# A change to a kernel

A Trainium2 kernel in raw Bass. Each change is traced through the code before it is run; then its result is given, and at the end why.

## The inputs

From the reference program:

~~~python
D_MODEL = 1024
BATCH = 1
SEQ = 512
DEPTH = 1
CHUNK = 64
Q_BLOCK = 128
CONV_DIM = D_MODEL // 2
CONV_WIDTH = 3
N_HEADS = 8
NOPE_DIM = 64
ROPE_DIM = 32
V_DIM = 64
Q_LORA = 384
KV_LORA = 256
ROPE_THETA = 10000.0
D_FF = 2816
PLE_DIM = 256
EPS = 1e-6
QK_DIM = NOPE_DIM + ROPE_DIM
SPLIT_SIZES = (CONV_DIM, CONV_DIM, CONV_DIM, Q_LORA, KV_LORA, ROPE_DIM, D_MODEL, D_MODEL)
N_IN = CONV_DIM * 3 + Q_LORA + KV_LORA + ROPE_DIM + 2 * D_MODEL
DEPTH_2 = 2
N_MIXERS = 3
EXPAND = 2
D_INNER = EXPAND * D_MODEL
GLA_HEADS = 4
GLA_DK = D_MODEL // GLA_HEADS
GLA_DV = D_INNER // GLA_HEADS
GLA_RANK = 16
GLA_GATE_NORM = 16.0
GLA_CHUNK = 64
DSA_HEADS = 16
DSA_HEAD_DIM = D_INNER // DSA_HEADS
IDX_HEADS = 8
IDX_DIM = 64
TOPK_MAX = 256
ATTN_SCALE = DSA_HEAD_DIM ** -0.5
INDEX_SCALE = (IDX_HEADS ** -0.5) * (IDX_DIM ** -0.5)
CONV_WIDTH_2 = 31
ROPE_THETA_2 = 500000.0
DSA_ROT_DIM = DSA_HEAD_DIM // 4
IDX_ROT_DIM = IDX_DIM // 4
ALPHA = (2 * DEPTH_2) ** 0.25
NORM_EPS = 1e-5
def setup_inputs(seed=0):
    out = dict(first_inputs(seed))
    for name, value in second_inputs(seed + 1).items():
        if name != "x":
            out[name + "_2"] = value
    return out
def setup_inputs(seed=0):
    import zlib
    import numpy as np
    out = dict(_drawn_inputs(seed))
    spreads = {}
    factors = {'g_q_lat': 8.0,
     'g_kv_lat': 7.359,
     'b_ffn_conv': 7.149,
     'gla_b_a_2': 7.194,
     'gla_gn_g_2': 8.0}
    for name, (base, spread) in spreads.items():
        noise = np.random.default_rng([zlib.crc32(name.encode()), seed]).standard_normal(out[name].shape)
        drawn = base * np.exp(spread * noise) if base else spread * noise
        out[name] = __import__('jax').numpy.asarray(drawn.astype(out[name].dtype))
    for name, factor in factors.items():
        out[name] = (out[name] * factor).astype(out[name].dtype)
    return out
~~~

## The kernel

This version passes the check below. Parts that the changes do not touch are left out, as marked.

~~~python
import numpy as np
from contextlib import ExitStack
import concourse.bass as bass
from concourse import mybir
F32 = mybir.dt.float32
F32R = mybir.dt.float32r
I32 = mybir.dt.int32
U32 = mybir.dt.uint32
ACT = mybir.ActivationFunctionType
ALU = mybir.AluOpType
P = 128
T = 512
QT = T // P
D = 1024
KD = D // P
# ... lines 16 to 20 left out
JF = DFF // P
# ... lines 22 to 27 left out
GH, GDK, GDV, GRANK = 4, 256, 512, 16
GATE_NORM = 16.0
CHUNK = 64
# ... lines 31 to 53 left out
SLOTS = 2
# ... lines 55 to 72 left out
GLA_BLOCKS = (GDV // P - 1,) + tuple(range(GDV // P - 1))
# ... lines 74 to 125 left out
class Steps:
    def __init__(self, sem, names, n=1):
        self.sem, self.names, self.n = sem, names, n
# ... lines 129 to 132 left out
    def at(self, name, i=0):
        return i * self.per + (self.credit + self.names.index(name) + 1)
    def done(self, ins, name):
# ... lines 136 to 147 stand in the diff
        def sb(name, shape, dt):
            return ctx.enter_context(nc.sbuf_tensor(name, shape, dt))
# ... lines 150 to 152 left out
        w_hi = sb("w_hi", [P, SLOTS, 8, P], F32R)
        w_lo = sb("w_lo", [P, SLOTS, 8, P], F32R)
# ... lines 155 to 159 left out
        ebuf = eb[:, 0:8, :]
        fbuf = eb[:, 8:16, :]
        r2 = sb("r2", [P, 32 * T], F32R)
        fx = sb("fx", [P, 12, T], F32)
# ... lines 164 to 167 left out
        st = sb("st", [P, 64], F32)
        ps = [ctx.enter_context(nc.psum_tensor(f"bank{b}", [P, T], F32)) for b in range(8)]
        def const(name):
            width = dict(CONST_COLS)[name]
            return cst[:, C0[name]:C0[name] + width]
        def gcol(name, i):
            return gain[:, bass.ds(G0[name] + i, 1)]
        ident, ones = const("ident"), const("ones")[:, 0:P]
        rs, acc, sq = fx[:, 0, :], fx[:, 1, :], fx[:, 2, :]
        def pair(at, n, x=r2):
# ... lines 178 to 199 left out
        at_hi, at_lo = pair(16, 3)
        ga_hi, ga_lo = pair(22, 5)
# ... lines 202 to 217 left out
        INDEX_BANKS = (0, 1, 3, 4, 5, 6)
# ... lines 219 to 232 left out
        krows = (slice(64, 128), slice(0, 64))
        rrows = (slice(0, 32), slice(64, 96))
        orows = (slice(0, 64), slice(64, 128))
        rs_square, conv_a, conv_c, conv_y, conv_b = fx[:, 2, :], fx[:, 1, :], fx[:, 9, :], fx[:, 10, :], fx[:, 11, :]
# ... lines 237 to 242 stand in the diff
            return fx[:, 3 if hh else 10, :]
        landed = [sem(f"landed{r}") for r in range(RAW)]
# ... lines 245 to 256 left out
        S = {}
# ... lines 258 to 260 left out
        M8 = range(KD)
# ... lines 262 to 299 left out
        def res_pairs(first, later):
            return [x for m in range(0, KD, 2) for x in [f"{a}{m + n}" for n in range(2) for a in first] + [f"{later}{m}", f"{later}{m + 1}"]]
        stage("res2", 1, ["e4", "sqrt", "e5", "hi0", "e6", "e7", "hi1", "k0", "k1"] + res_pairs(["hi"], "k")[4:],
              ["rs"] + res_pairs(["sc", "h"], "lo"), ["e4", "sum", "e5", "root", "e6"])
        stage("ple1", 1, ["g0", "g1", "sq0", "g2", "sq1", "g3", "sq2", "sq3"] + [f"{a}{m}" for m in range(4, KD) for a in ("g", "sq")],
              ["e0", "e1", "e2", "v1", "e3", "v2", "v3"] + [f"{a}{m}" for m in range(4, KD - 1) for a in "ev"] + [f"e{KD - 1}"], [])
        stage("res3", 1, ["sqrt"] + res_pairs(["hi"], "t"), ["rs"] + res_pairs(["sc", "h"], "lo"), ["sum", "root"])
        QK = ["q0", "q1", "k0", "k1"]
# ... lines 308 to 356 stand in the diff
            OUT, Y = [f"o{b}" for b in GLA_BLOCKS], [f"y{m}" for m in M8 if m % 2 == 0]
            gla_pe += gla_names(p, *OUT, "osum")
            if first:
                gla_pe += gla_names(n, "A0") + gla_names(p, *Y) + gla_names(n, "A1")
            elif inner:
                gla_pe += gla_names(n, "A0") + gla_names(p, *Y[:4 if n < GH - 1 else 2]) + gla_names(n, "A1")
# ... lines 363 to 390 left out
        for g, (n, first, end, tiles) in enumerate(index_groups()):
# ... lines 392 to 441 left out
        def _(sp):
# ... lines 443 to 468 left out
            def load_index_keys(r):
                keys, weights = U0["idx"] + 2, U0["idx"] + 5
                blocks = raw[:, r, :].rearrange("p (k n) -> p k n", n=P)
                sp.dma_start(blocks[:, :, ID:ID + IH], ins["weights"][weights].rearrange("p (k n) -> p k n", n=P)[:, :, 0:IH]).then_inc(wi_in, 16)
                sp.wait_ge(wi_in, 16)
                sp.dma_start(blocks[:, :, 0:ID], ins["weights"][keys].rearrange("p (k n) -> p k n", n=P)[:, :, 0:ID]).then_inc(landed[r], 16)
# ... lines 475 to 545 left out
        def _(pool):
# ... lines 547 to 551 left out
            def split_half(u, r):
# ... lines 553 to 556 left out
                pool.tensor_scalar(hi, raw[:, r, 0:4 * P], 1.0, 0.0, ALU.mult, ALU.add).then_inc(half_hi, 1)
                pool.wait_ge(half_hi, n)
                pool.tensor_tensor(lo, raw[:, r, 0:4 * P], hi.bitcast(F32), ALU.subtract).then_inc(half_ready, 1)
            def split(u, r, free, w=8 * P, at=0):
# ... lines 561 to 566 left out
                pool.tensor_scalar(hi, raw[:, r, at:w], 1.0, 0.0, ALU.mult, ALU.add).then_inc(hi_ready, 1)
                pool.wait_ge(hi_ready, u + 1)
                pool.tensor_tensor(lo, raw[:, r, at:w], hi.bitcast(F32), ALU.subtract).then_inc(split_ready, 1)
# ... lines 570 to 588 left out
        def _(pe):
            def split_mm(o, ah, al, bh, bl, start, stop, skip=False):
                pe.matmul(o, ah, bh, start=start, stop=False, skip_group_check=skip)
                pe.matmul(o, ah, bl, start=False, stop=False, skip_group_check=skip)
                return pe.matmul(o, al, bh, start=False, stop=stop, skip_group_check=skip)
            def blocks(o, s, kbs, xh, xl, stop=True, start=True):
# ... lines 595 to 598 left out
            def unit(u, parity, bank, xh=op_hi, xl=op_lo):
                pe.wait_ge(split_ready, u + 1)
                blocks(ps[bank][:, :], parity, [(k, k) for k in range(8)], xh, xl).then_inc(unit_done, 1)
# ... lines 602 to 641 left out
            blocks(ps[5][:, :], 0, [(k, k) for k in range(6, KD)], op_hi, op_lo, start=False).then_inc(unit_done, 1)
# ... lines 643 to 651 left out
            blocks(ps[6][:, :], 1, [(k, k) for k in range(6, KD)], op_hi, op_lo, start=False).then_inc(unit_done, 1)
# ... lines 653 to 692 left out
            def mla_key(n):
# ... lines 694 to 696 left out
                blocks(ps[0][:, :], attn_unit(f"h{n}") % 2, [(3 + k, k) for k in range(2)], kvn_hi, kvn_lo).then_inc(unit_done, 1)
# ... lines 698 to 783 left out
            def mix_out(u, s, m):
                pe.wait_ge(split_ready, u + 1)
                blocks(ps[4 * m + 2][:, :], s, [(k, k) for k in range(4)], ya_hi, ya_lo)
                blocks(ps[4 * m + 3][:, :], s, [(4 + k, k) for k in range(4)], ob_hi, ob_lo).then_inc(unit_done, 1)
# ... lines 788 to 816 left out
            blocks(ps[0][:, :], u % 2, late, mix_hi, mix_lo, start=False).then_inc(unit_done, 1)
            blocks(ps[1][:, :], (u + 1) % 2, early[4:] + late, mix_hi, mix_lo, start=False).then_inc(unit_done, 1)
# ... lines 819 to 879 left out
            blocks(ps[4][:, :], u % 2, [(k, k) for k in range(6, KD)], op_hi, op_lo, start=False).then_inc(unit_done, 1)
# ... lines 881 to 908 left out
                pe.wait_ge(up_d.sem, up_d.at("lo", HJ - 2))
# ... lines 910 to 925 left out
                                        pe.wait_ge(up_d.sem, up_d.at("lo", HJ - 1))
# ... lines 927 to 943 left out
                                    pe.wait_ge(up_d.sem, up_d.at("lo", HJ - 1))
# ... lines 945 to 1001 left out
            blocks(ps[4][:, :], (u + 3) % 2, [(k, k) for k in range(KD - 2, KD)], op_hi, op_lo, start=False).then_inc(unit_done, 1)
            res_blockwise(u + 1, res3_a, res3_d, False, range(3, 4))
            pe.wait_ge(d.sem, d.at("w_hi"))
            for m in range(KD):
                if m >= 4:
                    pe.wait_ge(d.sem, d.at(f"mn{m - 4}"))
                mm = pe.matmul(ps[4 + (m + 1) % 4][:, :], w_hi[0:rank_rows, (u + 5) % 2, m], ga_hi[0:rank_rows, 0], start=True, stop=True)
                if m < KD - 1:
# ... lines 1010 to 1019 stand in the diff
                if p == 0:
                    pe.wait_ge(gla_d.sem, gla_d.at(f"mn{4 + (3, 0, 1, 2).index(b)}"))
                    bank = 4 + (b + 2) % 4
                else:
                    bank = b
                    if p < GH - 1:
                        pe.wait_ge(a.sem, a.at(f"{('k0', 'q1', 'k1', 'q0')[b]}c_{p + 1}"))
# ... lines 1027 to 1032 left out
            def gla_values(c, p):
                u = gla_unit(f"v{c}_{p}")
                pe.wait_ge(split_ready, u + 1)
                for t in range(QT):
                    if c == 0:
                        if p:
                            pe.wait_ge(a.sem, a.at(f"{('k0', 'q1', 'k1', 'q0')[t]}c_{p}"))
                        else:
                            pe.wait_ge(gla_d.sem, gla_d.at(QK[t]))
# ... lines 1042 to 1052 left out
            def gla_query_key(x, p):
                b = ("k0", "q1", "k1", "q0").index(x)
                if p == 1 and x == "q0":
                    pe.wait_ge(a.sem, a.at("z1_0"))
                elif p == 1:
                    pe.wait_ge(d.sem, d.at(f"vl{b}_0"))
                elif b < 3:
                    pe.wait_ge(d.sem, d.at(f"y{5 + b}_{p - 2}"))
# ... lines 1061 to 1093 stand in the diff
                pe.wait_ge(d.sem, d.at(f"on3_{p}"))
                z.done(full_sum(7), f"osum_{p}")
            def gla_project(p, first=0, end=KD):
# ... lines 1097 to 1100 left out
                for m in range(first, end):
# ... lines 1102 to 1106 left out
                    bank = (7, 0, 1, 2)[m % 4]
# ... lines 1108 to 1111 left out
                    elif m < 4:
                        if p < GH - 1:
                            pe.wait_ge(d.sem, d.at(f"vl{bank}_{p + 1}"))
                        else:
                            pe.wait_ge(d.sem, d.at(f"y{m + 4}_{p - 1}"))
                    else:
                        pe.wait_ge(yd.sem, yd.at(f"y{m - 4}{name}"))
                        if p == GH - 2:
                            pe.wait_ge(a.sem, a.at(f"osqrt_{p + 1}" if bank == 7 else f"z{bank}_{p + 1}"))
# ... lines 1121 to 1260 left out
            blocks(ps[2][:, :], (u + 6) % 2, [(k, k) for k in range(KD)], x2_hi, x2_lo).then_inc(unit_done, 1)
# ... lines 1262 to 1339 left out
            def dsa_out(pair, c, first=0, end=8):
# ... lines 1341 to 1343 left out
                for b in range(first, end):
                    m, k = b // 4, 4 * c + b % 4
                    bank = (0, 3)[pair % 2] + m
# ... lines 1347 to 1414 left out
        def _(act):
            def hi(steps, name, o, i_):
                steps.done(act.activation(o, i_, ACT.Copy), name)
# ... lines 1418 to 1449 left out
            act.wait_ge(z.sem, z.at("sum"))
# ... lines 1451 to 1482 left out
            def mla_query_in(n):
                if n >= NH:
                    return
                act.wait_ge(z.sem, z.at(f"q_{n}"))
# ... lines 1487 to 1607 left out
            act.wait_ge(z.sem, z.at("sum"))
# ... lines 1609 to 1625 left out
            for half in (0, 1):
                name = f"up{half}"
                a, d, z = enter(act, "act", name)
                def ffn_block(i, banks):
                    for n, x in enumerate("gv"):
# ... lines 1631 to 1634 left out
                        a.done(act.activation(fx[:, 5 + n, :], ps[banks + n][:, :], ACT.Identity, bias=gcol("b_ffn_conv", blk),
                                              scale=gcol("conv_ffn_w", blk + 4 * JF)), f"{x}0")
# ... lines 1637 to 1676 left out
            def res_root(bank):
                act.wait_ge(z.sem, z.at("sum"))
# ... lines 1679 to 1736 left out
            for m in M8:
# ... lines 1738 to 1741 left out
                a.done(act.activation(ebuf[:, m], ps[4 + (m + 1) % 4][:, :], ACT.Abs, bias=gcol("gla_b_a_2", m)), f"ab{m}")
            for some in (range(2), range(2, KD)):
                for m in some:
                    act.wait_ge(a.sem, a.at(f"ab{m}"))
                    a.done(act.activation(ebuf[:, m], ebuf[:, m], ACT.Exp, scale=-1.0), f"ex{m}")
# ... lines 1747 to 1755 stand in the diff
            def gla_copy_out(n, p):
                if p >= GH:
# ... lines 1758 to 1764 stand in the diff
                if p == 0:
                    act.wait_ge(d.sem, d.at("g5_0"))
                else:
# ... lines 1768 to 1813 stand in the diff
                act.wait_ge(unit_done, gla_unit(f"v3_{p}") + 1)
                if p:
                    act.wait_ge(z.sem, z.at(f"o{GLA_BLOCKS[-1]}_{p - 1}"))
# ... lines 1817 to 1826 stand in the diff
                    if n >= 2:
                        act.wait_ge(d.sem, d.at(f"oacc{GLA_BLOCKS[n - 2]}_{p}"))
# ... lines 1829 to 1832 left out
            def gla_gated_high(b, p):
                act.wait_ge(d.sem, d.at(f"oz{b}_{p}"))
                if p == GH - 1:
                    act.wait_ge(z.sem, z.at(f"o{GLA_BLOCKS[-1]}_{p}"))
# ... lines 1837 to 1861 stand in the diff
                if first:
# ... lines 1863 to 1886 stand in the diff
                gla_gated_high(0, p)
# ... lines 1888 to 1891 left out
                gla_gated_high(1, p)
# ... lines 1893 to 1909 stand in the diff
                    if m % 4 < 3:
# ... lines 1911 to 1913 left out
                    hi(a, f"e{m}", ebuf[:, m, :], ps[m % 3][:, :])
# ... lines 1915 to 1975 left out
            for b in range(5):
# ... lines 1977 to 1980 left out
                bank = ps[INDEX_BANKS[b]]
# ... lines 1982 to 2075 left out
        def _(dve):
            def lo(steps, name, o, src, high):
                steps.done(dve.tensor_tensor(o, src, high.bitcast(F32), ALU.subtract), name)
            def mul(steps, name, o, x, y):
                steps.done(dve.tensor_tensor(o, x, y, ALU.mult), name)
            def add(steps, name, o, x, y):
# ... lines 2082 to 2084 left out
            def sync(steps, name, i=0):
                dve.wait_ge(steps.sem, steps.at(name, i))
            def at(tile, i):
                return tile[:, bass.ds(i, 1), :].rearrange("p a t -> p (a t)")
# ... lines 2089 to 2482 left out
            for m in range(0, KD, 2):
                res_sum(m, ebuf, "g_ple_post", ps[5][:, :], last_tile, "t")
                res_sum(m + 1, ebuf, "g_ple_post", ps[5][:, :], last_tile, "t")
                res_low(m, last_tile)
                res_low(m + 1, last_tile)
# ... lines 2488 to 2494 stand in the diff
            s = gla_up_unit % SLOTS
            d.done(dve.tensor_copy(w_hi[32:64, s], w_lo[0:32, s]), "w_lo")
            d.done(dve.tensor_copy(w_hi[64:96, s], w_hi[0:32, s]), "w_hi")
            for m in M8:
                sync(a, f"ab{m}")
                d.done(dve.tensor_scalar(gate_low(m), ps[4 + (m + 1) % 4][:, :], gcol("gla_b_a_2", m), 0.0, ALU.add, ALU.min), f"mn{m}")
# ... lines 2501 to 2509 stand in the diff
                sync(gate_a, f"ln{m}")
                sync(gate_d, f"mn{m}")
                d.done(dve.tensor_tensor(ebuf[:, m], gate_low(m), ebuf[:, m], ALU.subtract), f"g{m}_0")
# ... lines 2513 to 2585 stand in the diff
                    if n:
                        sync(d, f"oacc{GLA_BLOCKS[n - 1]}_{p}")
                    accumulate(d, f"oacc{b}_{p}", n == 0, gsq(n))
            def gla_gated(b, p):
                sync(a, f"z{b}_{p}")
                sync(a, f"osq{b}_{p}")
                stt(d, f"on{b}_{p}", gla_tile(b), h[:, 4 + b], gcol("gla_gn_g_2", p * 4 + b), ps[4 + b][:, :], ALU.mult, ALU.mult)
# ... lines 2593 to 2603 left out
            def gla_add(m, p):
# ... lines 2605 to 2607 left out
                    dve.wait_ge(unit_done, gla_unit(f"y{m // 2}_{p}") + 1)
                add(d, f"y{m}_{p}", fbuf[:, m], fbuf[:, m], ps[(7, 0, 1, 2)[m % 4]][:, :])
# ... lines 2610 to 2652 stand in the diff
                    gla_gated(1, p)
                    gla_gated(2, p)
# ... lines 2655 to 2662 left out
                if not first:
                    gla_gated(2, p)
                gla_normalised(2, p)
                gla_gated_low(1, p)
                gla_gated_low(2, p)
                if first:
# ... lines 2669 to 2702 stand in the diff
                    gla_scans(0, n + 1)
                    gla_add(3, p)
# ... lines 2705 to 2896 left out
            def dsa_mask(q, n):
                sync(z, f"s{q}_{n}")
                bias = fx[:, 3 + q, 0:P * (q + 1)] if q else const("causal")[:, T - P:T]
# ... lines 2900 to 2959 left out
def weight_units(a):
# ... lines 2961 to 2963 left out
        at = 0
# ... lines 2965 to 2973 left out
        for at, c, n in pieces:
# ... lines 2975 to 3014 left out
        first = half * HJ
# ... lines 3016 to 3028 left out
    qk = GH * GDK
# ... lines 3030 to 3073 left out
def constants():
# ... lines 3075 to 3080 left out
    mla, causal = np.zeros((P, T), np.float32), np.zeros((P, T), np.float32)
# ... lines 3082 to 3087 left out
    def frequencies(theta, rot, period):
        half = rot // 2
        inv = (np.float32(1.0) / np.float32(theta) ** (np.arange(half, dtype=np.float32) * np.float32(2.0 / rot))).astype(np.float32)
# ... lines 3091 to 3121 left out
~~~

## The check

Each version is built for the chip and then run in the instruction-level simulator with its race detector on. The run must end, and the outputs must be finite and agree with the reference within bounds. A version can fail by a data race, a semaphore race, a deadlock, NaN or inf, wrong values, a read of memory that it has not written, or a refusal by the build. The simulator fills memory that was never written with NaN and refuses most reads of bytes that still belong to an earlier tile.

## Change 1, to the kernel above

~~~diff
--- before.py
+++ after.py
@@ -136,12 +136,11 @@
         assert self.names[self.next] == name, (self.names[self.next], name)
         self.next = (self.next + 1) % self.per
         ins.then_inc(self.sem, 1)
-def q_span(j):
-    start = sum(T - (P * m + CHUNK) for m in range(j))
-    return start, T - (P * j + CHUNK)
-GLA_BANK = [(5, 0), (6, 0), (6, q_span(1)[1]), (5, q_span(0)[1])]
+GLA_BANK = [(4, 0), (5, 0), (6, 0), (5, T - P)]
+GLA_PIECES = (0, 1, 3, 2)
 GLA_PACK = [sum(T - P * m for m in range(j)) for j in range(QT)]
 GLA_AT = sum(T - P * m for m in range(QT))
+GLA_SET = T + GLA_AT
 def build(nc, ins, out):
     ctx = ExitStack()
     with ctx:
@@ -237,6 +236,20 @@
         GLA_ORDER = (0, 3, 1, 2)
         def gla_gated_out(p):
             return (go_hi, go_lo) if p < GH - 1 else (gv_hi, gv_lo)
+        def gla_gates(b):
+            return fx[:, 3 + b, :]
+        ga_spread = fx[:, 5:12, :].rearrange("p k t -> p (k t)")
+        def gla_key(b):
+            return ga_spread[:, b * GLA_SET:b * GLA_SET + T]
+        def gla_query(b):
+            return ga_spread[:, b * GLA_SET + T:(b + 1) * GLA_SET]
+        key_hi, key_lo = ga_hi[:, 0:2], ga_lo[:, 0:2]
+        query_hi, query_lo = [x[:, 2:5].rearrange("p k t -> p (k t)")[:, 0:GLA_AT] for x in (ga_hi, ga_lo)]
+        weight_hi, weight_lo = [x.rearrange("p k t -> p (k t)")[:, 0:GLA_AT] for x in (at_hi, at_lo)]
+        later_keys = const("reset")[:, 0:P]
+        def gla_product(j):
+            bank, c = GLA_BANK[j]
+            return ps[bank][:, c:c + T - j * P]
         def gla_tile(b):
             return h[:, 4 + b] if b == 3 else ps[4 + b][:, :]
         def dsa_query_tile(hh):
@@ -308,49 +321,44 @@
         rank_rows = 96
         gla_low_unit, gla_up_unit = U0["gla_a"] + 3, U0["gla_a"] + 5
         stage("gla_a", 1, ["ah0", "ah1"] + [f"ab{m}" for m in M8] + ["ex0", "ex1", "ln0", "ln1"] + [f"{a}{m}" for a in ("ex", "ln") for m in range(2, KD)],
-              ["zero_at", "al", "w_lo", "w_hi"] + [f"mn{m}" for m in M8] + QK, [f"a{m}" for m in range(KD - 1)])
+              ["later", "al", "w_lo", "w_hi"] + [f"mn{m}" for m in M8] + QK, [f"a{m}" for m in range(KD - 1)])
         def gla_names(p, *names):
             return [f"{x}_{p}" for x in names if 0 <= p < GH]
-        def gla_keys_act(b, p):
-            return gla_names(p, f"x{b}kt", f"h{b}kt", *[f"x{b}s{j}" for j in range(QT)])
-        def gla_queries_act(b, p):
-            return gla_names(p, f"h{b}ks", *[f"x{b}j{j}" for j in range(QT)])
+        def gla_decays_act(b, p):
+            return gla_names(p, *[f"x{b}k{j}" for j in range(QT)], *[f"x{b}q{j}" for j in range(QT)])
         def gla_scan_dve(b, p):
-            return gla_names(p, f"s64{b}", f"sgl{b}", f"ne{b}", f"po{b}")
+            return gla_names(p, f"sgl{b}", f"ne{b}", f"po{b}")
         def gla_queries_dve(b, p):
-            return gla_names(p, *[f"m{b}j{j}" for j in range(QT)])
+            return gla_names(p, *[f"m{b}q{j}" for j in range(1, QT)], f"l{b}q")
         def gla_gated(p):
             return gla_names(p, *[f"z{b}" for b in GLA_BLOCKS])
         VH, VL = [f"vh{t}" for t in range(QT)], [f"vl{t}" for t in range(QT)]
-        gla_act = (gla_names(0, "x0qt", "h0qt") + gla_keys_act(0, 0) + gla_queries_act(0, 0) + gla_gated(0)
-                   + gla_names(0, "h0qj", "x1qt", "x1kt", *VH, "h1qt") + gla_keys_act(1, 0)[1:] + gla_names(1, "q0c")
-                   + gla_queries_act(1, 0) + gla_names(1, "k0c") + gla_names(0, "h1qj") + gla_names(1, "q1c", "x0qt"))
-        gla_dve = (gla_names(0, "g0", "g1") + gla_scan_dve(0, 0) + gla_names(0, *[f"g{m}" for m in range(2, KD)], "m0qt", "l0qt", "m0kt", "l0kt", "m0ks", "l0ks")
-                   + gla_queries_dve(0, 0) + gla_names(0, "l0qj") + gla_scan_dve(1, 0) + gla_names(0, "m1qt", *VL, "l1qt", "m1kt", "l1kt", "m1ks", "l1ks")
-                   + gla_queries_dve(1, 0) + gla_names(0, "l1qj") + gla_scan_dve(0, 1))
+        gla_act = (gla_decays_act(0, 0) + gla_names(0, "h0k") + gla_gated(0) + gla_names(0, "h0q") + gla_decays_act(1, 0)
+                   + gla_names(0, *VH, "h1k") + gla_names(1, "q0c", "k0c") + gla_names(0, "h1q") + gla_names(1, "q1c") + gla_decays_act(0, 1))
+        gla_dve = (gla_names(0, "g0", "g1") + gla_scan_dve(0, 0) + gla_scan_dve(1, 0) + gla_names(0, *[f"g{m}" for m in range(2, KD)], "m0k", "m0q0", "l0k")
+                   + gla_queries_dve(0, 0) + gla_names(0, "m1k", *VL, "m1q0", "l1k") + gla_queries_dve(1, 0) + gla_scan_dve(0, 1))
         gla_pe = gla_names(0, "A0", "A1")
         for p in range(GH):
             first, inner, last, n = p == 0, 0 < p < GH - 1, p == GH - 1, p + 1
-            gla_act += gla_names(p, "ath") + gla_names(n, *["k1c"] * first)
-            gla_act += gla_names(n, *["q0c"] * inner, "h0qt") + gla_names(n, "x0kt", *["k0c"] * inner) + gla_keys_act(0, n)[1:]
-            gla_act += gla_names(n, *["q1c"] * inner) + gla_queries_act(0, n) + gla_names(n, *["k1c"] * (not first), "h0qj")
+            gla_act += gla_names(p, *[f"ath{j}" for j in GLA_PIECES]) + gla_names(n, *["k1c"] * first)
+            gla_act += gla_names(n, *["q0c", "k0c"] * inner, "h0k", *["q1c"] * inner, *["k1c"] * inner, "h0q")
             gla_act += gla_names(p, *["z3", "z0"] * last, *[f"osq{b}" for b in GLA_BLOCKS])
-            gla_act += gla_names(n, *["x1qt", "x1kt"] * inner) + gla_names(p, *["z3", "z0"] * inner, "osqrt", "oh0", "oh3")
+            gla_act += gla_decays_act(1, n) * inner + gla_names(p, *["z3", "z0"] * inner, "osqrt", "oh0", "oh3")
             gla_act += gla_names(p, *["z1", "z2"] * (not first), "oh1", "oh2")
-            gla_act += gla_names(n, *(VH + ["x1qt", "h1qt", "x1kt"]) * first, *["h1qt"] * (not first)) + gla_keys_act(1, n)[1:] + gla_queries_act(1, n)
-            gla_act += gla_names(n, *VH * (not first), "h1qj") + gla_names(n + 1, "x0qt")
-            gla_dve += gla_names(p, *[f"ad{j}" for j in range(QT)], *[f"{a}{j}" for j in range(QT) for a in ("ac", "ao")][:-1], "atl")
-            gla_dve += gla_names(n, "m0qt", "l0qt", "m0kt", "l0kt", "m0ks", "l0ks") + gla_queries_dve(0, n) + gla_names(n, "l0qj")
-            gla_dve += gla_names(p, *[f"oacc{b}" for b in GLA_BLOCKS]) + gla_scan_dve(1, n) * (not first) + gla_names(n, *["m1qt"] * (not first))
+            gla_act += (gla_names(n, *VH) + gla_decays_act(1, n)) * first + gla_names(n, "h1k")
+            gla_act += gla_names(n, *VH * (not first), "h1q") + gla_decays_act(0, n + 1)
+            gla_dve += gla_names(p, *[f"cp{j}" for j in GLA_PIECES], *[f"atl{j}" for j in GLA_PIECES])
+            gla_dve += gla_names(n, "m0k", "m0q0", "l0k") + gla_queries_dve(0, n)
+            gla_dve += gla_names(p, *[f"oacc{b}" for b in GLA_BLOCKS]) + gla_scan_dve(1, n) * (not first) + gla_names(n, *["m1k"] * (not first))
             gla_dve += gla_names(p, "on3", "on0", *["on1", "on2"] * first, "ors", "oz0", "oz3", "ol0", "ol3", *["on1"] * (not first), "oz1",
                                  *["on2"] * (not first), "oz2", "ol1", "ol2")
             if first:
-                gla_dve += gla_names(n, *VL) + gla_scan_dve(1, n) + gla_names(n, "m1qt", "l1qt", "m1kt") + gla_names(p, "y0")
-                gla_dve += gla_names(n, "l1kt", "m1ks") + gla_names(p, "y1") + gla_names(n, "l1ks") + gla_names(p, "y2") + gla_queries_dve(1, n)
-                gla_dve += gla_names(p, "y3") + gla_names(n, "l1qj") + gla_names(p, "y4", "y5") + gla_scan_dve(0, n + 1) + gla_names(p, "y6", "y7")
+                gla_dve += gla_names(n, *VL) + gla_scan_dve(1, n) + gla_names(n, "m1k", "m1q0", "l1k") + gla_names(p, "y0")
+                gla_dve += gla_names(n, "m1q1") + gla_names(p, "y1") + gla_names(n, "m1q2", "m1q3") + gla_names(p, "y2", "y3")
+                gla_dve += gla_names(n, "l1q") + gla_names(p, "y4", "y5") + gla_scan_dve(0, n + 1) + gla_names(p, "y6", "y7")
             elif inner:
-                gla_dve += gla_names(n, "l1qt", "m1kt", "l1kt", "m1ks", "l1ks") + gla_queries_dve(1, n) + gla_names(n, "vl0", "vl1", "vl2")
-                gla_dve += gla_names(p, "y0") + gla_names(n, "l1qj") + gla_names(p, "y1") + gla_names(n, "vl3") + gla_names(p, "y2")
+                gla_dve += gla_names(n, "m1q0", "l1k", "m1q1", "m1q2", "m1q3", "vl0", "vl1", "vl2")
+                gla_dve += gla_names(p, "y0") + gla_names(n, "l1q") + gla_names(p, "y1") + gla_names(n, "vl3") + gla_names(p, "y2")
                 gla_dve += gla_scan_dve(0, n + 1) + gla_names(p, "y3", *["y4", "y5", "y6", "y7"] * (n < GH - 1))
             else:
                 gla_dve += gla_names(p - 1, "y4", "y5", "y6", "y7")
@@ -1010,10 +1018,6 @@
                     z.done(mm, f"a{m}")
                 else:
                     mm.then_inc(unit_done, 1)
-            qt_h, kt_h, ks_h = ga_hi[:, 0], ga_hi[:, 1], ga_hi[:, 2]
-            qt_l, kt_l, ks_l = ga_lo[:, 0], ga_lo[:, 1], ga_lo[:, 2]
-            qj_h, qj_l = ga_hi[:, 3:5].rearrange("p k t -> p (k t)"), ga_lo[:, 3:5].rearrange("p k t -> p (k t)")
-            ath, atl = at_hi.rearrange("p k t -> p (k t)"), at_lo.rearrange("p k t -> p (k t)")
             gla_d = d
             a, d, z = enter(pe, "pe", "gla", ())
             def gla_gate(b, p):
@@ -1061,33 +1065,31 @@
                 u = gla_unit(f"{x}_{p}")
                 unit(u, u % 2, q0_bank(p) if x == "q0" else b)
             def gla_products(b, p):
-                pe.wait_ge(d.sem, d.at(f"l{b}qj_{p}"))
+                pe.wait_ge(d.sem, d.at(f"l{b}q_{p}"))
                 if b == 0:
                     if p == 0:
                         pe.wait_ge(a.sem, a.at("z2_0"))
                     else:
                         pe.wait_ge(d.sem, d.at(f"ol2_{p - 1}"))
                 for j in range(QT):
-                    t = slice(j * P, (j + 1) * P)
-                    split_mm(ps[4][:, t], kt_h[:, t], kt_l[:, t], qt_h[:, t], qt_l[:, t],
-                             b == 0 and j == 0, b == 1, skip=True)
-                    q0, n = q_span(j)
-                    bank, o = GLA_BANK[j]
-                    mm = split_mm(ps[bank][:, o:o + n], ks_h[:, t], ks_l[:, t], qj_h[:, q0:q0 + n], qj_l[:, q0:q0 + n],
-                                  b == 0 and o == 0, b == 1, skip=True)
+                    t, o = slice(j * P, (j + 1) * P), GLA_PACK[j]
+                    later = slice(o, o + T - j * P)
+                    mm = split_mm(gla_product(j), key_hi[:, b, t], key_lo[:, b, t], query_hi[:, later], query_lo[:, later],
+                                  b == 0 and GLA_BANK[j][1] == 0, b == 1, skip=True)
                 z.done(mm, f"A{b}_{p}")
             def gla_out(p):
                 pe.wait_ge(d.sem, d.at(f"vl3_{p}"))
-                pe.wait_ge(d.sem, d.at(f"atl_{p}"))
                 if p:
                     pe.wait_ge(d.sem, d.at(f"y{4 if p < GH - 1 else 0}_{p - 1}"))
                 for b in GLA_BLOCKS:
                     if p == 0 and 4 + b == q0_bank(1):
                         pe.wait_ge(a.sem, a.at("q0c_1"))
                     for j in range(QT):
-                        o = GLA_PACK[j]
+                        if b == GLA_BLOCKS[0]:
+                            pe.wait_ge(d.sem, d.at(f"atl{j}_{p}"))
+                        later = slice(GLA_PACK[j], GLA_PACK[j] + T - j * P)
                         mm = split_mm(ps[4 + b][:, j * P:T], gv_hi[:, j, b * P:(b + 1) * P], gv_lo[:, j, b * P:(b + 1) * P],
-                                      ath[:, o:o + T - j * P], atl[:, o:o + T - j * P], j == 0, j == QT - 1)
+                                      weight_hi[:, later], weight_lo[:, later], j == 0, j == QT - 1)
                     z.done(mm, f"o{b}_{p}")
             def gla_sum(p):
                 pe.wait_ge(d.sem, d.at(f"oacc2_{p}"))
@@ -1747,9 +1749,6 @@
                 for m in some:
                     act.wait_ge(a.sem, a.at(f"ex{m}"))
                     a.done(act.activation(ebuf[:, m], ebuf[:, m], ACT.Ln, bias=const("one")), f"ln{m}")
-            g64, gl = fx[:, 3, :], fx[:, 4, :]
-            ex, tm = fx[:, 5:7, :].rearrange("p k t -> p (k t)"), fx[:, 7:9, :].rearrange("p k t -> p (k t)")
-            atf = fx[:, 9:12, :].rearrange("p k t -> p (k t)")
             gsq = sweep((2, 0))
             inv = 1.0 / GATE_NORM
             a, d, z = enter(act, "act", "gla", ())
@@ -1758,7 +1757,7 @@
                     return
                 c = QK.index(n)
                 act.wait_ge(unit_done, gla_unit(f"{n}_{p}") + 1)
-                act.wait_ge(d.sem, d.at(f"m{n[1]}{'j3' if n[0] == 'q' else 'ks'}_{p - 1}"))
+                act.wait_ge(d.sem, d.at(f"m{n[1]}{'q3' if n[0] == 'q' else 'k'}_{p - 1}"))
                 a.done(act.activation(h[:, c], ps[(q0_bank(p), 1, 0, 2)[c]][:, :], ACT.Copy, scale=GDK ** -0.5 if c < 2 else 1.0), f"{n}c_{p}")
             def gla_gate(b, p):
                 act.wait_ge(unit_done, gla_unit(f"g{b}_{p}") + 1)
@@ -1768,46 +1767,34 @@
                     act.wait_ge(d.sem, d.at(f"{'ol' if b == 3 else 'on'}{b}_{p - 1}"))
                 bank = b if p else 4 + (b + 2) % 4
                 a.done(act.activation(h[:, 4 + b], ps[bank][:, :], ACT.Silu), f"z{b}_{p}")
-            def gla_query_decay(b, p):
+            def gla_decays(b, p):
                 if p >= GH:
                     return
                 act.wait_ge(d.sem, d.at(f"po{b}_{p}"))
-                a.done(act.activation(ex[:, 0:T], g64, ACT.Exp, scale=inv), f"x{b}qt_{p}")
+                gl, keys, queries = gla_gates(b), gla_key(b), gla_query(b)
+                for j in range(QT):
+                    t = slice(j * P, (j + 1) * P)
+                    a.done(act.activation(keys[:, t], gl[:, t], ACT.Exp, scale=-inv, bias=st[:, 8 * b + 4 + j:8 * b + 5 + j]), f"x{b}k{j}_{p}")
+                for j in range(QT):
+                    o = GLA_PACK[j]
+                    a.done(act.activation(queries[:, o:o + T - j * P], gl[:, j * P:T], ACT.Exp, scale=inv, bias=st[:, 8 * b + j:8 * b + j + 1]),
+                           f"x{b}q{j}_{p}")
+            def gla_key_high(b, p):
+                if p >= GH:
+                    return
+                act.wait_ge(d.sem, d.at(f"m{b}k_{p}"))
+                if p:
+                    act.wait_ge(z.sem, z.at(f"A{b}_{p - 1}"))
+                hi(a, f"h{b}k_{p}", key_hi[:, b], gla_key(b))
             def gla_query_high(b, p):
                 if p >= GH:
                     return
-                act.wait_ge(d.sem, d.at(f"m{b}qt_{p}"))
+                act.wait_ge(d.sem, d.at(f"m{b}q{QT - 1}_{p}"))
                 if b:
                     act.wait_ge(z.sem, z.at(f"A0_{p}"))
                 elif p:
                     act.wait_ge(z.sem, z.at(f"A1_{p - 1}"))
-                hi(a, f"h{b}qt_{p}", ga_hi[:, 0], tm[:, 0:T])
-            def gla_key_decay(b, p):
-                if p >= GH:
-                    return
-                act.wait_ge(d.sem, d.at(f"m{b}qt_{p}"))
-                a.done(act.activation(ex[:, 0:T], g64, ACT.Exp, scale=-inv), f"x{b}kt_{p}")
-            def gla_key_high(b, p):
-                if p >= GH:
-                    return
-                act.wait_ge(d.sem, d.at(f"m{b}kt_{p}"))
-                hi(a, f"h{b}kt_{p}", ga_hi[:, 1], tm[:, 0:T])
-                for j in range(QT):
-                    t = slice(j * P, (j + 1) * P)
-                    a.done(act.activation(ex[:, t], gl[:, t], ACT.Exp, scale=-inv, bias=st[:, 8 * b + 4 + j:8 * b + 5 + j]), f"x{b}s{j}_{p}")
-            def gla_state_high(b, p):
-                if p >= GH:
-                    return
-                act.wait_ge(d.sem, d.at(f"m{b}ks_{p}"))
-                hi(a, f"h{b}ks_{p}", ga_hi[:, 2], tm[:, 0:T])
-                for j in range(QT):
-                    q0, n = q_span(j)
-                    a.done(act.activation(ex[:, q0:q0 + n], gl[:, T - n:T], ACT.Exp, scale=inv, bias=st[:, 8 * b + j:8 * b + j + 1]), f"x{b}j{j}_{p}")
-            def gla_across_high(b, p):
-                if p >= GH:
-                    return
-                act.wait_ge(d.sem, d.at(f"m{b}j{QT - 1}_{p}"))
-                hi(a, f"h{b}qj_{p}", ga_hi[:, 3:5].rearrange("p k t -> p (k t)"), tm)
+                hi(a, f"h{b}q_{p}", query_hi, gla_query(b))
             def gla_values_high(p):
                 if p >= GH:
                     return
@@ -1817,10 +1804,11 @@
                 for t in range(QT):
                     hi(a, f"vh{t}_{p}", gv_hi[:, t], ps[t][:, :])
             def gla_weights_high(p):
-                act.wait_ge(d.sem, d.at(f"ac{QT - 1}_{p}"))
                 if p:
                     act.wait_ge(z.sem, z.at(f"o{GLA_BLOCKS[-1]}_{p - 1}"))
-                hi(a, f"ath_{p}", at_hi.rearrange("p k t -> p (k t)")[:, 0:GLA_AT], atf[:, 0:GLA_AT])
+                for j in GLA_PIECES:
+                    act.wait_ge(d.sem, d.at(f"cp{3 if j == 1 else j}_{p}"))
+                    hi(a, f"ath{j}_{p}", weight_hi[:, GLA_PACK[j]:GLA_PACK[j] + T - j * P], gla_product(j))
             def gla_squares(p):
                 for n, b in enumerate(GLA_BLOCKS):
                     act.wait_ge(z.sem, z.at(f"o{b}_{p}"))
@@ -1837,25 +1825,19 @@
                 elif p:
                     act.wait_ge(unit_done, gla_unit(f"y3_{p - 1}") + 1)
                 hi(a, f"oh{b}_{p}", gla_gated_out(p)[0][:, b], gla_tile(b))
-            gla_query_decay(0, 0)
-            gla_query_high(0, 0)
-            gla_key_decay(0, 0)
+            gla_decays(0, 0)
             gla_key_high(0, 0)
-            gla_state_high(0, 0)
             for b in GLA_BLOCKS:
                 gla_gate(b, 0)
-            gla_across_high(0, 0)
-            gla_query_decay(1, 0)
-            gla_key_decay(1, 0)
+            gla_query_high(0, 0)
+            gla_decays(1, 0)
             gla_values_high(0)
-            gla_query_high(1, 0)
             gla_key_high(1, 0)
             gla_copy_out("q0", 1)
-            gla_state_high(1, 0)
             gla_copy_out("k0", 1)
-            gla_across_high(1, 0)
+            gla_query_high(1, 0)
             gla_copy_out("q1", 1)
-            gla_query_decay(0, 1)
+            gla_decays(0, 1)
             for p in range(GH):
                 first, inner, last = p == 0, 0 < p < GH - 1, p == GH - 1
                 gla_weights_high(p)
@@ -1863,24 +1845,18 @@
                     gla_copy_out("k1", p + 1)
                 if inner:
                     gla_copy_out("q0", p + 1)
-                gla_query_high(0, p + 1)
-                gla_key_decay(0, p + 1)
-                if inner:
                     gla_copy_out("k0", p + 1)
                 gla_key_high(0, p + 1)
                 if inner:
                     gla_copy_out("q1", p + 1)
-                gla_state_high(0, p + 1)
-                if inner:
                     gla_copy_out("k1", p + 1)
-                gla_across_high(0, p + 1)
+                gla_query_high(0, p + 1)
                 if last:
                     gla_gate(3, p)
                     gla_gate(0, p)
                 gla_squares(p)
                 if inner:
-                    gla_query_decay(1, p + 1)
-                    gla_key_decay(1, p + 1)
+                    gla_decays(1, p + 1)
                     gla_gate(3, p)
                     gla_gate(0, p)
                 gla_root(p)
@@ -1893,17 +1869,12 @@
                 gla_gated_high(2, p)
                 if first:
                     gla_values_high(p + 1)
-                    gla_query_decay(1, p + 1)
-                    gla_query_high(1, p + 1)
-                    gla_key_decay(1, p + 1)
-                else:
-                    gla_query_high(1, p + 1)
+                    gla_decays(1, p + 1)
                 gla_key_high(1, p + 1)
-                gla_state_high(1, p + 1)
                 if not first:
                     gla_values_high(p + 1)
-                gla_across_high(1, p + 1)
-                gla_query_decay(0, p + 2)
+                gla_query_high(1, p + 1)
+                gla_decays(0, p + 2)
             def layer_norm(name, k, n):
                 a, d, z = enter(act, "act", name, ())
                 def project_out(m):
@@ -2488,7 +2459,7 @@
             a, d, z = enter(dve, "dve", "gla_a")
             def gate_low(m):
                 return h[:, 2 + m] if 2 <= m < 6 else fx[:, 5 + m if m < 2 else m - 6, :]
-            d.done(dve.memset(fx[:, 9:12, :], 0.0), "zero_at")
+            d.done(dve.tensor_tensor_scan(later_keys, ones, ident, 1.0, ALU.mult, ALU.subtract), "later")
             sync(a, "ah1")
             lo(d, "al", ga_hi[64:96, 0], ps[4][0:32, :], ga_hi[0:32, 0])
             dve.wait_ge(split_ready, gla_up_unit + 1)
@@ -2501,9 +2472,6 @@
             for c, n in enumerate(QK):
                 d.done(dve.tensor_scalar(h[:, c], ps[c][:, :], GDK ** -0.5 if c < 2 else 1.0, None, ALU.mult), n)
             gate_a, gate_d = a, d
-            g64, gl = fx[:, 3, :], fx[:, 4, :]
-            ex, tm = fx[:, 5:7, :].rearrange("p k t -> p (k t)"), fx[:, 7:9, :].rearrange("p k t -> p (k t)")
-            atf = fx[:, 9:12, :].rearrange("p k t -> p (k t)")
             gsq = sweep((2, 0))
             a, d, z = enter(dve, "dve", "gla", ())
             def gla_log_gate(m):
@@ -2513,73 +2481,53 @@
             def gla_scans(b, p):
                 if p >= GH:
                     return
-                g = ebuf[:, 2 * p + b]
+                g, gl = ebuf[:, 2 * p + b], gla_gates(b)
                 sync(d, f"g{2 * p + b}_0")
-                if b:
-                    sync(a, f"x0j{QT - 1}_{p}")
-                elif p:
-                    sync(a, f"x1j{QT - 1}_{p - 1}")
-                d.done(dve.tensor_tensor_scan(g64, const("reset"), g, 0.0, ALU.mult, ALU.add), f"s64{b}_{p}")
+                if p:
+                    sync(a, f"x{b}q{QT - 1}_{p - 1}")
                 d.done(dve.tensor_tensor_scan(gl, const("ones"), g, 0.0, ALU.mult, ALU.add), f"sgl{b}_{p}")
                 sync(d, f"sgl{b}_{p}")
-                ends = gl.rearrange("p (j t) -> p j t", t=P)[:, :, P - 1]
-                d.done(dve.tensor_scalar(st[:, 8 * b:8 * b + 4], ends, -1.0 / GATE_NORM, None, ALU.mult), f"ne{b}_{p}")
-                d.done(dve.tensor_scalar(st[:, 8 * b + 4:8 * b + 8], ends, 1.0 / GATE_NORM, None, ALU.mult), f"po{b}_{p}")
-            def gla_decayed(b, n, p):
+                middles = gl.rearrange("p (j t) -> p j t", t=P)[:, :, CHUNK - 1]
+                d.done(dve.tensor_scalar(st[:, 8 * b:8 * b + 4], middles, -1.0 / GATE_NORM, None, ALU.mult), f"ne{b}_{p}")
+                d.done(dve.tensor_scalar(st[:, 8 * b + 4:8 * b + 8], middles, 1.0 / GATE_NORM, None, ALU.mult), f"po{b}_{p}")
+            def gla_keys(b, p):
                 if p >= GH:
                     return
-                name = ("qt", "kt", "ks")[n]
-                if n < 2 and p:
-                    sync(a, f"{'qk'[n]}{b}c_{p}")
-                sync(a, f"x{b}{name}_{p}" if n < 2 else f"x{b}s{QT - 1}_{p}")
-                if n:
-                    sync(d, f"l{b}{('qt', 'kt')[n - 1]}_{p}")
-                elif b:
-                    sync(d, f"l0qj_{p}")
-                elif p:
-                    sync(d, f"l1qj_{p - 1}")
-                mul(d, f"m{b}{name}_{p}", tm[:, 0:T], h[:, b if n == 0 else 2 + b], ex[:, 0:T])
-            def gla_decayed_low(b, n, p):
+                if p:
+                    sync(a, f"k{b}c_{p}")
+                sync(a, f"x{b}k{QT - 1}_{p}")
+                mul(d, f"m{b}k_{p}", gla_key(b), h[:, 2 + b], gla_key(b))
+            def gla_keys_low(b, p):
                 if p >= GH:
                     return
-                name = ("qt", "kt", "ks")[n]
-                sync(a, f"h{b}{name}_{p}")
-                lo(d, f"l{b}{name}_{p}", ga_lo[:, n], tm[:, 0:T], ga_hi[:, n])
-            def gla_across(b, p):
+                sync(a, f"h{b}k_{p}")
+                lo(d, f"l{b}k_{p}", key_lo[:, b], gla_key(b), key_hi[:, b])
+            def gla_queries(b, p, blocks):
                 if p >= GH:
                     return
-                sync(d, f"l{b}ks_{p}")
-                for j in range(QT):
-                    q0, n = q_span(j)
-                    sync(a, f"x{b}j{j}_{p}")
-                    mul(d, f"m{b}j{j}_{p}", tm[:, q0:q0 + n], h[:, b, T - n:T], ex[:, q0:q0 + n])
-            def gla_across_low(b, p):
+                if p:
+                    sync(a, f"q{b}c_{p}")
+                for j in blocks:
+                    later = gla_query(b)[:, GLA_PACK[j]:GLA_PACK[j] + T - j * P]
+                    sync(a, f"x{b}q{j}_{p}")
+                    mul(d, f"m{b}q{j}_{p}", later, h[:, b, j * P:T], later)
+            def gla_queries_low(b, p):
                 if p >= GH:
                     return
-                sync(a, f"h{b}qj_{p}")
-                lo(d, f"l{b}qj_{p}", ga_lo[:, 3:5].rearrange("p k t -> p (k t)"), tm, ga_hi[:, 3:5].rearrange("p k t -> p (k t)"))
+                sync(a, f"h{b}q_{p}")
+                lo(d, f"l{b}q_{p}", query_lo, gla_query(b), query_hi)
             def gla_value_low(t, p):
                 sync(a, f"vh{t}_{p}")
                 lo(d, f"vl{t}_{p}", gv_lo[:, t], ps[t][:, :], gv_hi[:, t])
             def gla_weights(p):
                 sync(z, f"A1_{p}")
                 dve.sem_inc(dve_held, 1)
-                for j in range(QT):
-                    o = GLA_PACK[j]
-                    if j == 0 and p:
-                        sync(d, f"atl_{p - 1}")
-                    d.done(dve.copy_predicated(atf[:, o:o + P], const("tri").bitcast(U32), ps[4][:, j * P:(j + 1) * P]), f"ad{j}_{p}")
-                for j in range(QT):
-                    o = GLA_PACK[j]
-                    q0, n = q_span(j)
-                    bank, c = GLA_BANK[j]
-                    sync(d, f"ad{j}_{p}")
-                    d.done(dve.tensor_copy(atf[0:CHUNK, o + CHUNK:o + P], ps[bank][0:CHUNK, c:c + CHUNK]), f"ac{j}_{p}")
-                    if j < QT - 1:
-                        d.done(dve.tensor_copy(atf[:, o + P:o + T - j * P], ps[bank][:, c + CHUNK:c + n]), f"ao{j}_{p}")
-                sync(a, f"ath_{p}")
-                lo(d, f"atl_{p}", at_lo.rearrange("p k t -> p (k t)")[:, 0:GLA_AT], atf[:, 0:GLA_AT],
-                   at_hi.rearrange("p k t -> p (k t)")[:, 0:GLA_AT])
+                for j in GLA_PIECES:
+                    d.done(dve.copy_predicated(gla_product(j)[:, 0:P], later_keys.bitcast(U32), const("causal")[:, 0:P]), f"cp{j}_{p}")
+                for j in GLA_PIECES:
+                    later = slice(GLA_PACK[j], GLA_PACK[j] + T - j * P)
+                    sync(a, f"ath{3 if j == 1 else j}_{p}")
+                    lo(d, f"atl{j}_{p}", weight_lo[:, later], gla_product(j), weight_hi[:, later])
             def gla_square_sums(p):
                 for n, b in enumerate(GLA_BLOCKS):
                     sync(a, f"osq{b}_{p}")
@@ -2610,43 +2558,34 @@
             gla_log_gate(0)
             gla_log_gate(1)
             gla_scans(0, 0)
+            gla_scans(1, 0)
             for m in range(2, KD):
                 gla_log_gate(m)
-            gla_decayed(0, 0, 0)
-            gla_decayed_low(0, 0, 0)
-            gla_decayed(0, 1, 0)
-            gla_decayed_low(0, 1, 0)
-            gla_decayed(0, 2, 0)
-            gla_decayed_low(0, 2, 0)
-            gla_across(0, 0)
-            gla_across_low(0, 0)
-            gla_scans(1, 0)
-            gla_decayed(1, 0, 0)
+            gla_keys(0, 0)
+            gla_queries(0, 0, (0,))
+            gla_keys_low(0, 0)
+            gla_queries(0, 0, (1, 2, 3))
+            gla_queries_low(0, 0)
+            gla_keys(1, 0)
             for t in range(QT):
                 gla_value_low(t, 0)
-            gla_decayed_low(1, 0, 0)
-            gla_decayed(1, 1, 0)
-            gla_decayed_low(1, 1, 0)
-            gla_decayed(1, 2, 0)
-            gla_decayed_low(1, 2, 0)
-            gla_across(1, 0)
-            gla_across_low(1, 0)
+            gla_queries(1, 0, (0,))
+            gla_keys_low(1, 0)
+            gla_queries(1, 0, (1, 2, 3))
+            gla_queries_low(1, 0)
             gla_scans(0, 1)
             for p in range(GH):
                 first, inner, n = p == 0, 0 < p < GH - 1, p + 1
                 gla_weights(p)
-                gla_decayed(0, 0, n)
-                gla_decayed_low(0, 0, n)
-                gla_decayed(0, 1, n)
-                gla_decayed_low(0, 1, n)
-                gla_decayed(0, 2, n)
-                gla_decayed_low(0, 2, n)
-                gla_across(0, n)
-                gla_across_low(0, n)
+                gla_keys(0, n)
+                gla_queries(0, n, (0,))
+                gla_keys_low(0, n)
+                gla_queries(0, n, (1, 2, 3))
+                gla_queries_low(0, n)
                 gla_square_sums(p)
                 if not first:
                     gla_scans(1, n)
-                    gla_decayed(1, 0, n)
+                    gla_keys(1, n)
                 gla_gated(3, p)
                 gla_gated(0, p)
                 if first:
@@ -2669,34 +2608,29 @@
                     for t in range(QT):
                         gla_value_low(t, n)
                     gla_scans(1, n)
-                    gla_decayed(1, 0, n)
-                    gla_decayed_low(1, 0, n)
-                    gla_decayed(1, 1, n)
+                    gla_keys(1, n)
+                    gla_queries(1, n, (0,))
+                    gla_keys_low(1, n)
                     gla_add(0, p)
-                    gla_decayed_low(1, 1, n)
-                    gla_decayed(1, 2, n)
+                    gla_queries(1, n, (1,))
                     gla_add(1, p)
-                    gla_decayed_low(1, 2, n)
+                    gla_queries(1, n, (2, 3))
                     gla_add(2, p)
-                    gla_across(1, n)
                     gla_add(3, p)
-                    gla_across_low(1, n)
+                    gla_queries_low(1, n)
                     gla_add(4, p)
                     gla_add(5, p)
                     gla_scans(0, n + 1)
                     gla_add(6, p)
                     gla_add(7, p)
                 elif inner:
-                    gla_decayed_low(1, 0, n)
-                    gla_decayed(1, 1, n)
-                    gla_decayed_low(1, 1, n)
-                    gla_decayed(1, 2, n)
-                    gla_decayed_low(1, 2, n)
-                    gla_across(1, n)
+                    gla_queries(1, n, (0,))
+                    gla_keys_low(1, n)
+                    gla_queries(1, n, (1, 2, 3))
                     for t in range(3):
                         gla_value_low(t, n)
                     gla_add(0, p)
-                    gla_across_low(1, n)
+                    gla_queries_low(1, n)
                     gla_add(1, p)
                     gla_value_low(3, n)
                     gla_add(2, p)
~~~

### Trace

1. The diff, hunk by hunk.
 - Constants: `q_span` goes. `GLA_BANK` is (4,0),(5,0),(6,0),(5,384). `GLA_PIECES` and `GLA_SET` are new.
 - Views: gates in fx 3 and 4; keys and queries in fx 5..11; `key_*`, `query_*`, `weight_*` over ga and at; `later_keys` over the "reset" constant.
 - Stage lists: new names for act and dve.
 - PE: one product per block j instead of two; `gla_out` waits per piece.
 - ACT: `gla_decays`, `gla_key_high`, `gla_query_high`, pieces of `ath`, new call order.
 - DVE: the scan "later" replaces the memset; `gla_scans`, keys and queries multiplied in place, the mask written into PSUM; new call order.

2. Sizes. `GLA_AT` = 512+384+256+128 = 1280 and `GLA_SET` = 1792. Two sets take 3584 = 7·512, exactly fx 5..11. `query_hi` takes 1280 of the 1536 columns of ga 2:5, and `weight_hi` 1280 of the 1536 of at. Products: j=0 fills bank 4; j=1 takes columns 0..383 of bank 5; j=2 takes 0..255 of bank 6; j=3 takes 384..511 of bank 5. All are in bounds and disjoint.

3. Does j=3 accumulate on stale data? At b=0 the start flag is set for j=0, 1, 2 and clear for j=3. On j=1 it clears the bits of the whole of bank 5, as the Trainium skill's PSUM page states. TensorE keeps matmul order, so j=3 finds clear bits and overwrites. At b=1 nothing starts and everything adds. No later start touches bank 5 between them in the printed lines; Y uses banks 7, 0, 1, 2.

4. Is the arithmetic the same? `st[8b+j]` = -mid/16 and `st[8b+4+j]` = +mid/16, mid being the sum at column 63 of block j. Key factor: exp(-(gl-mid)/16). Query factor: exp((gl-mid)/16) for all t ≥ 128j. Their product is exp((gl_q-gl_k)/16), the decay wanted, for diagonal and later blocks alike.

5. Can it overflow? Positive exponents span at most 64 steps in either factor, as the old `kt` did. Only a masked pair multiplies both, over up to 127 steps. Overflow there needs a mean log gate near -11. The spread of `gla_b_a_2` is not printed; a plain gate bias is unlikely to reach that. Small queries underflow only where the weight is negligible.

6. Mask. `tensor_tensor_scan(later_keys, ones, ident, 1.0, mult, subtract)`: in row p the state stays 1 for columns below p and is 0 from column p on. Row is key and column is query, so 1 marks keys later than the query. The predicated copy writes `const("causal")[:, 0:P]` there. `dsa_mask` uses the last P columns of that constant for the diagonal, which fits zeros in the first P, but the fill lines are left out. Output is fp32 in PSUM, and both SBUF inputs start at partition 0: legal.

7. Is "later" done before `cp0`? `sync(gate_d, f"mn{m}")` waits on the same semaphore at a later count, and "later" is the first name of that stage. Closed. The only printed reader of "reset", the 64-column scan, is removed.

8. PSUM sharing in `gla_weights`. DVE issues cp0, cp1, cp3, cp2 on banks 4, 5, 5, 6. ACT reads piece 0 after cp0, while DVE is on bank 5. Piece 1 waits for cp3, so both writes to bank 5 are over. Piece 2 waits for cp2. DVE's atl0 waits ath0; atl1 waits ath3, so ACT has left bank 5; atl3 follows; atl2 waits ath2. ACT and DVE are never left unordered on one bank. The list orders match `GLA_PIECES`.

9. Does PE write a bank too early? `gla_out` begins with block 3, bank 7, which holds no piece. Its waits for atl0, atl1, atl2 all precede the first write to bank 4, and atl2 is last on DVE. The p=0 gates in banks 4..7 are read before A0 by `z2_0`, the last of 3, 0, 1, 2.

10. Buffers between heads. `gla_scans(b,p)` waits `x{b}q3_{p-1}`, after which ACT has finished reading gl and st. ACT refills keys and queries after `po{b}_p`; in the lists po0_1 follows l0q_0, po1_1 follows l1q_0, po0_2 follows l0q_1, po1_2 follows l1q_1. So the DVE readers are past. For p=0, fx 5 and 6 hold mn0 and mn1, read by g0 and g1, which precede po0_0. Fx 0, 1 and h 4..7 hold the others, untouched by the early decays.

11. Operand buffers. `h{b}k_p` waits `A{b}_{p-1}`. The single query buffer is guarded by `A0_p` for b=1 and by `A1_{p-1}` for b=0. The low halves follow the high ones. At p=0 the rank operand in `ga_hi[:, 0]` is overwritten by h0k only after m0k, hence after g7, mn7 and the last gate matmul. `h` is refilled after `m{b}k` or `m{b}q3`, now its only reader.

12. In-place work. `m{b}k` waits x{b}k3 and each `m{b}q{j}` waits its own `x{b}q{j}`. ACT's rounding waits for m{b}k or m{b}q3, and DVE's low half waits on that rounding. No adjacent DVE pair reads a fresh result without such a wait.

13. Deadlock, first trip. ACT does x0, h0k (needs m0k), gates, h0q (needs m0q3), x1, VH, h1k, q0c, k0c, h1q. DVE does m0k, m0q0, l0k, m0q1..3, l0q, m1k, VL, m1q0, l1k, m1q1..3, l1q. Each wait names something earlier on the other side. h1q needs A0_0, which needs l0q and z2, both earlier. Loop p=0: A0_1 needs l0q_1 and ol2_0; y0..y3 come before l1q_1, which needs only A0_1 and m1q3; A1_1 then runs.

14. Middle trip p=1: k0c_2, q0c_2 precede m0k_2, m0q0_2; x1 of head 2 follows the squares and DVE's scan follows oacc; h1k_2 follows m1k_2; h1q_2 follows VH, with DVE's l1q after vl0..2 and y0. Last trip: n=4 gives empty names and early returns. Called names match the lists in all three cases. Some PE call order is left out, but the relative places of k0c and k1c before the last query rounding are the old ones.

15. Weighing. No certain fault appears. The riskiest access is the shared bank 5, closed by the `3 if j == 1 else j` waits on both engines. The open points are the unprinted zeros of "causal", the size of the masked exponent and left-out users of old names. The forecast is a pass.

Verdict before the run: it passes the check (chance of passing: 80 in 100).

### Result

The version passed the check. It also gave the right result on a Trainium2 chip.

## Why change 1 passed

A near version failed with a data race:

~~~text
PsumBankConflict: PSUM bank conflict (core 0): Activation READ(bank5) and the earlier DVE WRITE(bank5) both use PSUM bank 5, partitions 0-31, and nothing orders them: the earlier instruction is DVE instruction #684 and engine Activation is only synchronized with DVE instructions through #682.
Prior Instruction I-12949 : DVE CopyPredicated out=[dt.float32@bank5_set+384:[[512, 128], [1, 128]]] in=[dt.uint32@cst_set+1792:[[2313, 128], [1, 128]], dt.float32@cst_set+1152:[[2313, 128], [1, 128]]]  update:S[dve_gla]++1
[cut]
~~~

From that version to this one:

~~~diff
--- before.py
+++ after.py
@@ -138,4 +138,5 @@
         ins.then_inc(self.sem, 1)
 GLA_BANK = [(4, 0), (5, 0), (6, 0), (5, T - P)]
+GLA_PIECES = (0, 1, 3, 2)
 GLA_PACK = [sum(T - P * m for m in range(j)) for j in range(QT)]
 GLA_AT = sum(T - P * m for m in range(QT))
@@ -340,5 +341,5 @@
         for p in range(GH):
             first, inner, last, n = p == 0, 0 < p < GH - 1, p == GH - 1, p + 1
-            gla_act += gla_names(p, *[f"ath{j}" for j in range(QT)]) + gla_names(n, *["k1c"] * first)
+            gla_act += gla_names(p, *[f"ath{j}" for j in GLA_PIECES]) + gla_names(n, *["k1c"] * first)
             gla_act += gla_names(n, *["q0c", "k0c"] * inner, "h0k", *["q1c"] * inner, *["k1c"] * inner, "h0q")
             gla_act += gla_names(p, *["z3", "z0"] * last, *[f"osq{b}" for b in GLA_BLOCKS])
@@ -347,5 +348,5 @@
             gla_act += (gla_names(n, *VH) + gla_decays_act(1, n)) * first + gla_names(n, "h1k")
             gla_act += gla_names(n, *VH * (not first), "h1q") + gla_decays_act(0, n + 1)
-            gla_dve += gla_names(p, *[f"cp{j}" for j in range(QT)], *[f"atl{j}" for j in range(QT)])
+            gla_dve += gla_names(p, *[f"cp{j}" for j in GLA_PIECES], *[f"atl{j}" for j in GLA_PIECES])
             gla_dve += gla_names(n, "m0k", "m0q0", "l0k") + gla_queries_dve(0, n)
             gla_dve += gla_names(p, *[f"oacc{b}" for b in GLA_BLOCKS]) + gla_scan_dve(1, n) * (not first) + gla_names(n, *["m1k"] * (not first))
@@ -1806,6 +1807,6 @@
                 if p:
                     act.wait_ge(z.sem, z.at(f"o{GLA_BLOCKS[-1]}_{p - 1}"))
-                for j in range(QT):
-                    act.wait_ge(d.sem, d.at(f"cp{j}_{p}"))
+                for j in GLA_PIECES:
+                    act.wait_ge(d.sem, d.at(f"cp{3 if j == 1 else j}_{p}"))
                     hi(a, f"ath{j}_{p}", weight_hi[:, GLA_PACK[j]:GLA_PACK[j] + T - j * P], gla_product(j))
             def gla_squares(p):
@@ -2522,9 +2523,9 @@
                 sync(z, f"A1_{p}")
                 dve.sem_inc(dve_held, 1)
-                for j in range(QT):
+                for j in GLA_PIECES:
                     d.done(dve.copy_predicated(gla_product(j)[:, 0:P], later_keys.bitcast(U32), const("causal")[:, 0:P]), f"cp{j}_{p}")
-                for j in range(QT):
+                for j in GLA_PIECES:
                     later = slice(GLA_PACK[j], GLA_PACK[j] + T - j * P)
-                    sync(a, f"ath{j}_{p}")
+                    sync(a, f"ath{3 if j == 1 else j}_{p}")
                     lo(d, f"atl{j}_{p}", weight_lo[:, later], gla_product(j), weight_hi[:, later])
             def gla_square_sums(p):
~~~

The easiest place to break was PSUM bank 5. `GLA_BANK` puts piece 1 at (5, 0) and piece 3 at (5, T - P), so ACT's rounding of piece 1 and DVE's masking of piece 3 use one bank on all partitions. Disjoint columns do not help: the Trainium skill's PSUM page says two engines collide per bank and quadrant, whatever the address.

The passing version masks in the order `GLA_PIECES = (0, 1, 3, 2)` and has ACT wait for `cp{3 if j == 1 else j}`. ACT therefore enters bank 5 only after both masks there are done. In the other direction, `sync(a, f"ath{3 if j == 1 else j}_{p}")` keeps DVE's subtraction of piece 1 behind ACT's read of piece 3.

The near version waited for `cp{j}` in the order of `range(QT)`. Its message names a DVE CopyPredicated at `bank5_set+384`, which is cp3, instruction #684, and an ACT read of bank 5 synchronized only through #682. Counting back, #682 is cp1, so the read is likely the rounding of piece 1. Its mirror wait, `ath{j}`, left DVE's atl1 unordered with ACT's read of piece 3 as well; that second pair was not run to a message.

The trace in hindsight. Step 8 decided it: it named bank 5 as shared and closed both directions with the waits that the near version lacked.

Step 11 is false where it says "now its only reader": the q columns of `h` are read by `m{b}q0` to `m{b}q3`, four multiplies. The wait on `q3`, the last of them in DVE order, still covers the refill.

Step 6 rested on the left-out fill of "causal", step 5 on unprinted gate sizes, and step 14 partly on left-out PE call order. The pass settles these for the test's inputs: the mask values are right, no overflow reached the outputs, and no old name was still in use. The chip run gave the right result too.

To carry over. When a change lets a second engine work piece by piece on PSUM, list which pieces share a bank, and check that at each hand-over the first access of the engine taking that bank waits for the last access of the engine leaving it, in both directions, even where the columns are disjoint.
